# A change to a kernel

A Trainium2 kernel in raw Bass. Each change is traced through the code before it is run; then its result is given, and at the end why.

## The inputs

From the reference program:

~~~python
D_MODEL = 1024
BATCH = 1
SEQ = 4096
DEPTH = 1
N_Q_HEADS = 8
N_KV_HEADS = 2
HEAD_DIM = D_MODEL // 16
ATTN_WIDTH = N_Q_HEADS * HEAD_DIM
KV_WIDTH = N_KV_HEADS * HEAD_DIM
WINDOW = 128
BLOCK = 128
POOL_WIDTH = D_MODEL // 2
POOL_WINDOWS = (2, 4, 8, 16)
N_POOL_GROUPS = 4
POOL_GROUP = POOL_WIDTH // N_POOL_GROUPS
IN_WIDTH = ATTN_WIDTH + 2 * KV_WIDTH + ATTN_WIDTH + 2 * POOL_WIDTH + 2 * D_MODEL
EPS = 1e-6
NEG_INF = -1e30
kernel_name = "hybrid_gated_swa_pool_encoder"
_drawn_inputs = setup_inputs
def setup_inputs(seed: int = 0) -> dict:
    key = jax.random.key(seed)
    ks = jax.random.split(key, 11)
    f32 = jnp.float32
    x = jax.random.normal(ks[0], (BATCH, SEQ, D_MODEL), f32)
    norm_g = 1.0 + 0.1 * jax.random.normal(ks[1], (DEPTH, D_MODEL), f32)
    w_in = jax.random.normal(ks[2], (DEPTH, D_MODEL, IN_WIDTH), f32) * D_MODEL ** -0.5
    attn_sink = jax.random.normal(ks[3], (DEPTH, N_Q_HEADS), f32)
    pool_w = jax.random.normal(ks[4], (DEPTH, N_POOL_GROUPS, POOL_GROUP, POOL_GROUP), f32) * POOL_GROUP ** -0.5
    pool_scale = 1.0 + 0.1 * jax.random.normal(ks[5], (DEPTH, POOL_WIDTH), f32)
    w_branch_a = jax.random.normal(ks[6], (DEPTH, ATTN_WIDTH, D_MODEL), f32) * ATTN_WIDTH ** -0.5
    w_branch_b = jax.random.normal(ks[7], (DEPTH, POOL_WIDTH, D_MODEL), f32) * POOL_WIDTH ** -0.5
    w_out = jax.random.normal(ks[8], (DEPTH, D_MODEL, D_MODEL), f32) * D_MODEL ** -0.5
    final_norm_g = 1.0 + 0.1 * jax.random.normal(ks[9], (D_MODEL,), f32)
    return {"x": x, "norm_g": norm_g, "w_in": w_in, "attn_sink": attn_sink,
            "pool_w": pool_w, "pool_scale": pool_scale, "w_branch_a": w_branch_a,
            "w_branch_b": w_branch_b, "w_out": w_out, "final_norm_g": final_norm_g}
def setup_inputs(seed=0):
    import zlib
    import numpy as np
    out = dict(_drawn_inputs(seed))
    spreads = {}
    factors = {'attn_sink': 6.813}
    for name, (base, spread) in spreads.items():
        noise = np.random.default_rng([zlib.crc32(name.encode()), seed]).standard_normal(out[name].shape)
        drawn = base * np.exp(spread * noise) if base else spread * noise
        out[name] = __import__('jax').numpy.asarray(drawn.astype(out[name].dtype))
    for name, factor in factors.items():
        out[name] = (out[name] * factor).astype(out[name].dtype)
    return out
~~~

## The kernel

This version passes the check below. Parts that the changes do not touch are left out, as marked.

~~~python
from contextlib import ExitStack
import concourse.bass as bass
from concourse import mybir
F32 = mybir.dt.float32
F32R = mybir.dt.float32r
BF16 = mybir.dt.bfloat16
ALU = mybir.AluOpType
ACT = mybir.ActivationFunctionType
P = 128
D = 1024
S = 4096
HD = 64
NH = 8
G = 4
WINDOWS = (2, 4, 8, 16)
NG = len(WINDOWS)
EPS = 1e-6
MASKED = -1e30
T = 512
NB = T // P
CHUNKS = S // T
LAST = CHUNKS - 1
KD = D // P
HW = T + P
KW = T + 2 * P
LEFT = 8
UW = LEFT + HW
FRESH = LEFT + P
UNITS = 2 * NB
HEAD_TILES = [("k", 0), ("v", 0)] + [("q", j) for j in range(4)] + [("za", j) for j in range(4)]
STEPS = [[("u", 0)], [("zb", 0)], [("u", 1)], [("zb", 1), ("mix", 0)], [("u", 2)],
         [("zb", 2), ("mix", 1)], [("u", 3)], [("zb", 3), ("mix", 2)], [("ga", 0)]]
GATE_TILES = [("gb", 0), ("mix", 3)] + [(k, j) for j in range(KD) for k in ("ga", "gb", "ab")][2:]
OUT_TILES = [("out", i) for i in range(8)]
TILES = HEAD_TILES + [t for s in STEPS for t in s] + GATE_TILES + OUT_TILES
NW = len(TILES)
SPLITS = 3
RAWS = 2
INDEX = {t: w for w, t in enumerate(TILES)}
DENSE = [t for t in TILES if t[0] not in ("mix", "ab", "out")]
DVE_LAST = [t for t in DENSE if t[0] in ("k", "q", "za", "zb")]
ACT_LAST = [t for t in DENSE if t[0] in ("v", "u", "ga", "gb")]
assert NW % SPLITS == 0 and NW % RAWS == 0 and len(DENSE) % 2 == 0
def cols_of(kind):
    return P if kind == "mix" else D
def build(nc, x, w_in_t, w_ab_t, w_out_t, pool_w, attn_sink, pool_scale, norm_g, final_g, out):
    with ExitStack() as ctx:
        def sb(name, shape, dt=F32):
            return ctx.enter_context(nc.sbuf_tensor(name, shape, dt))
        def sem(name):
            return ctx.enter_context(nc.semaphore(name))
        h_hi = sb("h_hi", [P, KD, HW], F32R)
        h_lo = sb("h_lo", [P, KD, HW], F32R)
        qa = [sb(f"qa{kv}", [P, 4, T], F32R) for kv in range(2)]
        po_hi = sb("po_hi", [P, NG, T], F32R)
        po_lo = sb("po_lo", [P, NG, T], F32R)
# ... lines 57 to 62 left out
        sums = sb("sums", [P, 2, T + 16])
# ... lines 64 to 79 left out
        row_sum = sb("row_sum", [P, 2, G])
# ... lines 81 to 87 left out
        za = arena_f[:, 3 * D:5 * D].rearrange("p (j t) -> p j t", j=4)
        zb = arena_f[:, 5 * D:6 * D].rearrange("p (j t) -> p j t", j=2)
# ... lines 90 to 92 left out
        prod = sb("prod", [P, G, P])
# ... lines 94 to 96 left out
        pooled_hi = arena_r[:, 6 * T:7 * T]
        pooled_lo = arena_r[:, 7 * T:8 * T]
        mg_hi = [arena_r[:, j * 2 * T:j * 2 * T + T] for j in range(KD)]
        mg_lo = [arena_r[:, j * 2 * T + T:(j + 1) * 2 * T] for j in range(KD)]
        bank = [ctx.enter_context(nc.psum_tensor(f"bank{i}", [P, T], F32)) for i in range(8)]
        mix_bank, pv_bank, t_bank = bank[1], bank[2], bank[3:6]
# ... lines 103 to 122 left out
        exp_done = sem("exp_done")
        den_done = sem("den_done")
        norm_done = sem("norm_done")
        pt_done = sem("pt_done")
        pt_hi_done = sem("pt_hi_done")
        pt_lo_done = sem("pt_lo_done")
        pv_done = sem("pv_done")
        low_read = sem("low_read")
        pv_read = sem("pv_read")
        prod_done = sem("prod_done")
        at_hi_done = sem("at_hi_done")
        at_lo_done = sem("at_lo_done")
        sum_step = sem("sum_step")
        pooled_f = sem("pooled_f")
        edge_done = sem("edge_done")
        pooled_h = sem("pooled_h")
        pooled_l = sem("pooled_l")
        po_hi_done = sem("po_hi_done")
        po_lo_done = sem("po_lo_done")
# ... lines 142 to 159 left out
        y_sq = sem("y_sq")
        y_ms = sem("y_ms")
        y_rstd = sem("y_rstd")
        y_norm = sem("y_norm")
        stored = [sem(f"stored{m}") for m in range(NB)]
        N_CONST = 4
        AHEAD = NB + 1
        def count(c, per, i, unit=1):
            value = (c * per + i) * unit
            return max(value, 0) if isinstance(c, int) else value
        def last_read(c, t, back=0):
            if t in DVE_LAST:
                return dve_read, count(c, len(DVE_LAST), DVE_LAST.index(t) + 1 - back * len(DVE_LAST))
            return act_read, count(c, len(ACT_LAST), ACT_LAST.index(t) + 1 - back * len(ACT_LAST))
        def dense_bank(t):
            return bank[6 + DENSE.index(t) % 2]
        def fresh(c):
            return T - P if is_last(c) else T
        def is_first(c):
            return isinstance(c, int) and c == 0
        def is_last(c):
            return isinstance(c, int) and c == LAST
        def key_tiles(c, b):
            lo = 1 if is_first(c) and b == 0 else 0
            hi = 2 if is_last(c) and b == NB - 1 else 3
            return lo, hi
        def over_chunks(eng, chunk):
            chunk(0)
            with eng.Fori(1, LAST) as c:
                chunk(c)
            chunk(LAST)
        def signals(lo, hi, kt):
            return 2 if (lo == 1 and kt == 1) or (hi == 2 and kt == 1) else 1
        def pooled_at(g):
            return sums[:, 1 - g % 2, 0:T]
        block = ctx.enter_context(nc.Block())
        @block.sync
        def _(sp):
            def load_weight(c, w):
                kind, j = TILES[w]
                n = cols_of(kind)
                at = {"q": 0, "k": 4, "v": 5, "za": 6, "u": 10, "zb": 14, "ga": 18, "gb": 26}
                src = (pool_w[j] if kind == "mix" else w_ab_t[j] if kind == "ab" else
                       w_out_t[j] if kind == "out" else w_in_t[at[kind] + j])
                sp.wait_ge(split_lo, count(c, NW, w + 1 - RAWS))
                sp.dma_start(raw[:, w % RAWS, 0:n], src).then_inc(raw_in[w % RAWS], 16)
            def load_rows(c, m):
                if m < 2:
                    sp.wait_ge(merged_l, count(c, KD, KD))
                else:
                    sp.wait_ge(x_turned, count(c, NB, AHEAD + m - 1))
                slot = m % 2
                tile = (c * NB + AHEAD + m) % (S // P)
                sp.dma_start(xn[:, slot, :], x[bass.ds(tile * P, P), :]).then_inc(x_in[slot], 16)
            def chunk(c):
                for w in range(NW):
                    if w == INDEX[("ga", 2)]:
                        sp.wait_ge(pt_done, count(c, 3 * UNITS, 3 * UNITS))
                        sp.wait_ge(prod_done, count(c, UNITS, UNITS))
                        sp.wait_ge(po_lo_done, count(c, NG, NG))
                        for m in range(NB):
                            sp.dma_start(y[:, m, :], x[bass.ds(c * T + m * P, P), :])\
                              .then_inc(res_in[m], 16)
                    if not is_last(c):
                        if w == INDEX[("out", 4)]:
                            load_rows(c, 0)
                            load_rows(c, 1)
                        if w == INDEX[("out", 7)]:
                            load_rows(c, 2)
                    if not (is_first(c) and w < RAWS):
                        load_weight(c, w)
                if not is_last(c):
                    load_rows(c, 3)
            for i in range(AHEAD):
                sp.dma_start(xn[:, i, :], x[i * P:(i + 1) * P, :]).then_inc(x_first[i], 16)
                if i < RAWS:
                    load_weight(0, i)
            over_chunks(sp, chunk)
            for m in range(NB):
                sp.wait_ge(stored[m], 16 * CHUNKS)
        @block.gpsimd
        def _(pool):
            nc.gpsimd.memset(ident[:, :], 0.0).then_inc(s_made, 1)
            nc.gpsimd.memset(eps[:, :], EPS).then_inc(s_made, 1)
            nc.gpsimd.memset(minus_half[:, :], -0.5).then_inc(s_made, 1)
# ... lines 245 to 248 left out
            def rstd_of(c, per, i, col, sq, ms_sem, rs_sem):
                pool.wait_ge(sq, count(c, per, i))
                nc.gpsimd.tensor_tensor(ms[:, col:col + 1], ssq[:, col:col + 1], eps[:, :],
                                        ALU.add).then_inc(ms_sem, 1)
                pool.wait_ge(ms_sem, count(c, per, i))
                nc.gpsimd.tensor_tensor(rstd[:, col:col + 1], ms[:, col:col + 1], minus_half[:, :],
                                        ALU.pow).then_inc(rs_sem, 1)
# ... lines 256 to 258 left out
            nc.gpsimd.iota(dist, pattern=[[-1, 3 * P]], base=P, channel_multiplier=1,
                           allow_small_or_imprecise_dtypes=True).then_inc(s_made, 1)
            nc.gpsimd.iota(recip[:, :], pattern=[[1, 16]], base=1, channel_multiplier=0,
                           allow_small_or_imprecise_dtypes=True).then_inc(s_made, 1)
            nc.gpsimd.iota(recip_down[:, :], pattern=[[-1, 16]], base=16, channel_multiplier=0,
                           allow_small_or_imprecise_dtypes=True).then_inc(s_made, 1)
            for i in range(2, AHEAD):
                rstd_of(0, 0, i + 1, 4 + i, x_sq, x_ms, x_rstd)
            pool.wait_ge(s_cdve, 8)
            nc.gpsimd.affine_select(out=bias[:, :, :], in_=bias[:, :, :], compare_op=ALU.is_ge, fill=MASKED,
                                    base=0, pattern=[[0, NH], [1, 3 * P]], channel_multiplier=-1)\
                     .then_inc(s_made, 1)
            pool.wait_ge(s_made, 9)
            nc.gpsimd.affine_select(out=bias[:, :, :], in_=bias[:, :, :], compare_op=ALU.is_ge, fill=MASKED,
                                    base=2 * P, pattern=[[0, NH], [-1, 3 * P]], channel_multiplier=1)\
                     .then_inc(s_made, 1)
            def chunk(c):
                if is_last(c):
                    pool.wait_ge(kvu_moved, 5 * LAST)
                    end = LEFT + T
                    nc.gpsimd.memset(u[:, :, end:end + LEFT], 0.0).then_inc(s_made, 1)
                    pool.wait_ge(s_made, 11)
                done = 0
                for g, win in enumerate(WINDOWS):
                    a = LEFT - win // 2
                    step, width, src = 1, T + win - 2, u[:, g, a:a + T + win - 1]
                    pool.wait_ge(*last_read(c, ("u", g)))
                    if g:
                        pool.wait_ge(pooled_l, count(c, NG, g))
                    else:
                        pool.wait_ge(y_sq, count(c, NB, 0))
                        pool.wait_ge(pooled_l, count(c, NG, 0))
                    which = 0
                    while True:
                        dst = sums[:, which, 0:width]
                        if step > 1:
                            pool.wait_ge(sum_step, count(c, 10, done))
                        nc.gpsimd.tensor_tensor(dst, src[:, 0:width], src[:, step:step + width],
                                                ALU.add).then_inc(sum_step, 1)
                        done += 1
                        step *= 2
                        if step == win:
                            break
                        src, which, width = sums[:, which, :], 1 - which, width - step
                if not is_last(c):
                    for m in range(NB):
                        rstd_of(c, NB, AHEAD + m + 1, 4 + m % 2, x_sq, x_ms, x_rstd)
                for m in range(NB):
                    rstd_of(c, NB, m + 1, m, y_sq, y_ms, y_rstd)
            over_chunks(pool, chunk)
        @block.scalar
        def _(act):
            def split(c, w):
                if w >= NW and is_last(c):
                    return
                n = cols_of(TILES[w % NW][0])
                act.wait_ge(raw_in[w % RAWS], count(c, NW // RAWS, w // RAWS + 1, 16))
                act.wait_ge(tile_done, count(c, NW, w - SPLITS + 1))
                nc.scalar.activation(w_hi[:, w % SPLITS, 0:n], raw[:, w % RAWS, 0:n],
                                     ACT.Copy).then_inc(split_hi, 1)
            def rows_square(c, per, i, slot):
                if per:
# ... lines 321 to 352 left out
            def evacuate(c, t):
                kind, j = t
                src = dense_bank(t)
                act.wait_ge(tile_done, count(c, NW, INDEX[t] + 1))
                n = fresh(c)
                if kind == "k":
                    act.wait_ge(kvu_moved, count(c, 5, 0))
                    for kv in range(2):
                        rows = slice(kv * HD, (kv + 1) * HD)
                        for to in (slice(0, HD), slice(HD, P)):
                            ins = nc.scalar.activation(k_hi[kv][to, 2 * P:2 * P + n], src[rows, 0:n],
                                                       ACT.Copy)
                            if is_first(c):
                                ins = nc.scalar.activation(k_hi[kv][to, P:2 * P], bank[0][rows, 0:P],
                                                           ACT.Copy)
                    ins.then_inc(hi_kq, 1)
                elif kind == "v":
                    ins = nc.scalar.activation(v_t[:, 0:n], src[:, 0:n], ACT.Copy)
                    if is_first(c):
                        ins = nc.scalar.activation(v_t[:, T:T + P], bank[1][:, 0:P], ACT.Copy)
                    ins.then_inc(act_read, 1)
                elif kind == "q":
                    act.wait_ge(tile_done, count(c, NW, INDEX[("ab", KD - 1)] + 1 - NW))
                    for kv in range(2):
                        rows = slice(kv * HD, (kv + 1) * HD)
                        ins = nc.scalar.activation(qa[kv][rows, j, :], src[rows, :], ACT.Copy,
                                                   scale=HD ** -0.5)
                    ins.then_inc(hi_kq, 1)
                elif kind == "za":
                    if j == 0:
                        for m in range(NB):
                            act.wait_ge(stored[m], count(c, 1, 0, 16))
                    nc.scalar.activation(za[:, j, :], src[:, :], ACT.Tanh, scale=0.5).then_inc(tanh_z, 1)
                elif kind == "zb":
                    if j >= 2:
                        act.wait_ge(po_lo_done, count(c, NG, j - 1))
                    nc.scalar.activation(zb[:, j % 2, :], src[:, :], ACT.Tanh, scale=0.5)\
                      .then_inc(tanh_z, 1)
                elif kind == "u":
                    act.wait_ge(kvu_moved, count(c, 5, 0))
                    ins = nc.scalar.activation(u[:, j, FRESH:FRESH + n], src[:, 0:n], ACT.Copy)
                    if is_first(c):
                        ins = nc.scalar.activation(u[:, j, LEFT:FRESH], pv_bank[:, 0:P], ACT.Copy)
                    ins.then_inc(act_read, 1)
                elif kind in ("ga", "gb"):
                    if j < 2:
                        act.wait_ge(pt_done, count(c, 3 * UNITS, 3 * UNITS))
                    else:
                        act.wait_ge(merged_l, count(c, KD, j - 1))
                    nc.scalar.activation(gate[:, j % 2, "ab".index(kind[1]), :], src[:, :], ACT.Tanh,
                                         scale=0.5).then_inc(act_read, 1)
            def exps(c, n):
                b, kv = divmod(n, 2)
                lo, hi = key_tiles(c, b)
                act.wait_ge(neg_done, count(c, UNITS, n + 1))
                for j in range(G):
                    pj = p[:, n % 2, j, lo * P:hi * P]
                    nc.scalar.activation(pj, pj, ACT.Exp, bias=minus_max[:, n % 2, j:j + 1],
                                         accum_out=row_sum[:, n % 2, j:j + 1])
                act.wait_ge(sink_in, count(c, UNITS, n + 1))
                nc.scalar.activation(sink_term[:, n % 2, :], sink_term[:, n % 2, :],
                                     ACT.Exp).then_inc(exp_done, 1)
# ... lines 415 to 421 left out
            def take_low(c, n):
                b, kv = divmod(n, 2)
                act.wait_ge(pv_done, count(c, UNITS, n + 1))
                act.wait_ge(at_lo_done, count(c, NB, b))
                nc.scalar.activation(prod[kv * HD:(kv + 1) * HD, :, :],
                                     pv_bank[HD:P, :].rearrange("p (j q) -> p j q", j=G),
                                     ACT.Copy).then_inc(low_read, 1)
            def v_hi_of(c):
                nt = fresh(c) // P
                act.wait_ge(v_turned, count(c, 1, 1))
                act.wait_ge(kvu_moved, count(c, 5, 0))
                ins = nc.scalar.activation(
                    v[:, 2:2 + nt, :, 0, :],
                    t_bank[0][:, 0:nt * P].rearrange("p (b v f) -> p b v f", v=2, f=HD), ACT.Copy)
                if is_first(c):
                    ins = nc.scalar.activation(
                        v[:, 1, :, 0, :], t_bank[1][:, 0:P].rearrange("p (v f) -> p v f", v=2), ACT.Copy)
                ins.then_inc(v_hi_done, 1)
            def merge_hi(c, j):
                act.wait_ge(merged_f, count(c, KD, j + 1))
                nc.scalar.activation(mg_hi[j], gate[:, j % 2, 0, :], ACT.Copy).then_inc(merged_h, 1)
            def attention_hi(c, b):
                act.wait_ge(prod_done, count(c, UNITS, 2 * b + 2))
                nc.scalar.activation(qa[0][:, :, b * P:(b + 1) * P], prod[:, :, :],
                                     ACT.Copy).then_inc(at_hi_done, 1)
            def pooled_his(c, g):
                act.wait_ge(pooled_f, count(c, NG, g + 1))
                act.wait_ge(tile_done, count(c, NW, INDEX[("mix", g - 1)] + 1 if g else 0))
                nc.scalar.activation(pooled_hi, pooled_at(g), ACT.Copy).then_inc(pooled_h, 1)
            def pool_out_hi(c, g):
                act.wait_ge(mix_read, count(c, NG, g + 1))
                nc.scalar.activation(po_hi[:, g, :], zb[:, g % 2, :], ACT.Copy).then_inc(po_hi_done, 1)
            def finish(c, tiles):
                for t in sorted(tiles, key=lambda t: t[0] != "mix"):
                    if t[0] == "mix":
                        pool_out_hi(c, t[1])
                    elif t[0] == "ab":
                        merge_hi(c, t[1])
                    elif t[0] != "out":
                        evacuate(c, t)
                for t in tiles:
                    split(c, INDEX[t] + SPLITS)
            def chunk(c):
                for t in HEAD_TILES[:-1]:
                    finish(c, [t])
                    if t == ("q", 1):
                        v_hi_of(c)
                for s, tiles in enumerate(STEPS):
                    finish(c, STEPS[s - 1] if s else HEAD_TILES[-1:])
                    if s:
                        pt_his(c, s - 1)
                    if s >= 3 and s % 2 == 1:
                        attention_hi(c, (s - 3) // 2)
                    if s < UNITS:
                        exps(c, s)
                    if s:
                        take_low(c, s - 1)
                    if s >= 2 and s % 2 == 0:
                        pooled_his(c, s // 2 - 1)
                attention_hi(c, NB - 1)
                finish(c, STEPS[-1])
                finish(c, GATE_TILES[:2])
                for t in GATE_TILES[2:]:
                    finish(c, [t])
                w = INDEX[("out", 0)]
                for i in range(8):
                    split(c, w + SPLITS)
                    w += 1
                    if not is_last(c):
                        if 2 <= i < 6:
                            if i == 2:
                                act.wait_ge(h_moved, count(c, 2, 2))
                            rows_hi(c, NB, AHEAD + i - 1, P + (i - 2) * P)
                        if i in (0, 1, 3, 4):
                            m = (0, 1, None, 2, 3)[i]
                            rows_square(c, NB, AHEAD + m + 1, m % 2)
                for m in range(NB):
                    act.wait_ge(y_done, count(c, 8, NB + m + 1))
                    act.wait_ge(y_sq, count(c, NB, m))
                    nc.scalar.activation(junk, y[:, m, :], ACT.Square, scale=D ** -0.5,
                                         accum_out=ssq[:, m:m + 1]).then_inc(y_sq, 1)
                for m in range(NB):
                    act.wait_ge(y_norm, count(c, NB, m + 1))
                    act.dma_start(out[bass.ds(c * T + m * P, P), :], y[:, m, :]).then_inc(stored[m], 16)
            over_chunks(act, chunk)
        @block.vector
        def _(dve):
            def split(c, w):
                if w >= NW and is_last(c):
                    return
                n = cols_of(TILES[w % NW][0])
                dve.wait_ge(split_hi, count(c, NW, w + 1))
                nc.vector.tensor_tensor(w_lo[:, w % SPLITS, 0:n], raw[:, w % RAWS, 0:n],
                                        w_hi[:, w % SPLITS, 0:n].bitcast(F32),
                                        ALU.subtract).then_inc(split_lo, 1)
            def rows_norm(c, per, i, slot):
                dve.wait_ge(x_rstd, count(c, per, i))
                nc.vector.scalar_tensor_tensor(xn[:, slot, :], xn[:, slot, :], rstd[:, 4 + slot:5 + slot],
                                               g_norm[:, :], ALU.mult, ALU.mult).then_inc(x_norm, 1)
            def rows_lo(c, per, i, at, b=4):
                dve.wait_ge(h_hi_done, count(c, per, i))
# ... lines 523 to 550 left out
            def evacuate(c, t):
                kind, j = t
                src = dense_bank(t)
                n = fresh(c)
                if kind == "k":
                    dve.wait_ge(hi_kq, count(c, 5, 1))
                    for kv in range(2):
                        rows = slice(kv * HD, (kv + 1) * HD)
                        ins = nc.vector.tensor_tensor(
                            k_lo[rows, 2 * P:2 * P + n], src[rows, 0:n],
                            k_hi[kv][rows, 2 * P:2 * P + n].bitcast(F32), ALU.subtract)
                        if is_first(c):
                            ins = nc.vector.tensor_tensor(
                                k_lo[rows, P:2 * P], bank[0][rows, 0:P],
                                k_hi[kv][rows, P:2 * P].bitcast(F32), ALU.subtract)
                    ins.then_inc(dve_read, 1)
                elif kind == "q":
                    dve.wait_ge(hi_kq, count(c, 5, j + 2))
                    for kv in range(2):
                        rows, to = slice(kv * HD, (kv + 1) * HD), slice((1 - kv) * HD, (2 - kv) * HD)
                        ins = nc.vector.scalar_tensor_tensor(
                            qa[kv][to, j, :], src[rows, :], HD ** -0.5, qa[kv][rows, j, :].bitcast(F32),
                            ALU.mult, ALU.subtract)
                    ins.then_inc(dve_read, 1)
                elif kind in ("za", "zb"):
                    dst = za[:, j, :] if kind == "za" else zb[:, j % 2, :]
                    dve.wait_ge(tanh_z, count(c, 8, (0 if kind == "za" else 4) + j + 1))
                    nc.vector.scalar_tensor_tensor(dst, dst, 1.0, src[:, :], ALU.add,
                                                   ALU.mult).then_inc(dve_read, 1)
            def maxima(c, n, heads):
                b, kv = divmod(n, 2)
                lo, hi = key_tiles(c, b)
                for j in heads:
                    dve.wait_ge(qk_done, count(c, 4 * UNITS, 4 * n + j + 1))
                    if j == 0:
                        dve.wait_ge(pt_done, count(c, 3 * UNITS, 3 * (n - 1)))
                    nc.vector.memset(waiter[:, n % 2, j:j + 1], 0.0)
                    nc.vector.tensor_tensor_reduce(
                        p[:, n % 2, j, lo * P:hi * P], bank[j % 2][:, lo * P:hi * P],
                        bias[:, kv * G + j, lo * P:hi * P], 1.0, -3.0e38, ALU.add, ALU.max,
                        row_max[:, n % 2, j:j + 1]).then_inc(max_done, 1)
            def shift(c, n):
                kv = n % 2
                dve.wait_ge(max_done, count(c, 4 * UNITS, 4 * n + 4))
                nc.vector.scalar_tensor_tensor(minus_max[:, n % 2, :], row_max[:, n % 2, :], -1.0,
                                               minus_sink[:, kv * G:kv * G + G], ALU.mult,
                                               ALU.min).then_inc(neg_done, 1)
                dve.wait_ge(neg_done, count(c, UNITS, n + 1))
                nc.vector.tensor_tensor(sink_term[:, n % 2, :], sink[:, kv * G:kv * G + G],
                                        minus_max[:, n % 2, :], ALU.add).then_inc(sink_in, 1)
            def normalise(c, n):
                lo, hi = key_tiles(c, n // 2)
                dve.wait_ge(exp_done, count(c, UNITS, n + 1))
                nc.vector.tensor_tensor(row_sum[:, n % 2, :], row_sum[:, n % 2, :],
                                        sink_term[:, n % 2, :], ALU.add).then_inc(den_done, 1)
                dve.wait_ge(den_done, count(c, 2 * UNITS, 2 * n + 1))
                nc.vector.reciprocal(row_sum[:, n % 2, :], row_sum[:, n % 2, :]).then_inc(den_done, 1)
                dve.wait_ge(den_done, count(c, 2 * UNITS, 2 * n + 2))
                for j in range(G):
                    pj = p[:, n % 2, j, lo * P:hi * P]
                    ins = nc.vector.tensor_scalar(pj, pj, row_sum[:, n % 2, j:j + 1], 0.5, ALU.mult,
                                                  ALU.mult)
                ins.then_inc(norm_done, 1)
            def pt_los(c, n):
                lo, hi = key_tiles(c, n // 2)
                for kt in range(lo, hi):
                    dve.wait_ge(pt_hi_done, count(c, 3 * UNITS, 3 * n + kt + 1))
                    nc.vector.tensor_tensor(pt_lo[kt], t_bank[kt][:, :], pt_hi[kt].bitcast(F32),
                                            ALU.subtract).then_inc(pt_lo_done, signals(lo, hi, kt))
            def product(c, n):
                b, kv = divmod(n, 2)
                rows = slice(kv * HD, (kv + 1) * HD)
                dve.wait_ge(low_read, count(c, UNITS, n + 1))
                nc.vector.tensor_tensor(prod[rows, :, :],
                                        pv_bank[0:HD, :].rearrange("p (j q) -> p j q", j=G),
                                        prod[rows, :, :], ALU.add).then_inc(pv_read, 1)
                dve.wait_ge(pv_read, count(c, UNITS, n + 1))
                nc.vector.tensor_tensor(prod[rows, :, :], prod[rows, :, :],
                                        za[rows, :, b * P:(b + 1) * P], ALU.mult).then_inc(prod_done, 1)
            def attention_lo(c, b):
                dve.wait_ge(at_hi_done, count(c, NB, b + 1))
                nc.vector.tensor_tensor(qa[1][:, :, b * P:(b + 1) * P], prod[:, :, :],
                                        qa[0][:, :, b * P:(b + 1) * P].bitcast(F32),
                                        ALU.subtract).then_inc(at_lo_done, 1)
            def pooled(c, g):
                win = WINDOWS[g]
                total = sums[:, g % 2, :]
                here = u[:, g, LEFT:LEFT + T]
                dve.wait_ge(sum_step, count(c, 10, (g + 1) * (g + 2) // 2))
                lo = win // 2 if is_first(c) else 0
                hi = T - (win // 2 - 1) if is_last(c) else T
                ends = []
                if lo:
                    ends.append((slice(0, lo), recip[:, win // 2 - 1:win - 1]))
                if hi < T:
                    ends.append((slice(hi, T), recip_down[:, 16 - win + 1:16 - win // 2]))
                for cols, r in ends:
                    nc.vector.tensor_tensor(total[:, cols], total[:, cols], r, ALU.mult)\
                      .then_inc(edge_done, 1)
                    edges[0] += 1
                    dve.wait_ge(edge_done, edges[0])
                    nc.vector.tensor_tensor(pooled_at(g)[:, cols], total[:, cols], here[:, cols],
                                            ALU.subtract)
                nc.vector.scalar_tensor_tensor(pooled_at(g)[:, lo:hi], total[:, lo:hi], 1.0 / win,
                                               here[:, lo:hi], ALU.mult, ALU.subtract)\
                  .then_inc(pooled_f, 1)
            edges = [0]
            def pooled_los(c, g):
                dve.wait_ge(pooled_h, count(c, NG, g + 1))
                nc.vector.tensor_tensor(pooled_lo, pooled_at(g), pooled_hi.bitcast(F32),
                                        ALU.subtract).then_inc(pooled_l, 1)
            def gate_mixed(c, g):
                dve.wait_ge(tile_done, count(c, NW, INDEX[("mix", g)] + 1))
                nc.vector.scalar_tensor_tensor(zb[:, g % 2, :], mix_bank[:, :],
                                               half_scale[:, g:g + 1], zb[:, g % 2, :], ALU.mult,
                                               ALU.mult).then_inc(mix_read, 1)
            def pool_out_lo(c, g):
                dve.wait_ge(po_hi_done, count(c, NG, g + 1))
                nc.vector.tensor_tensor(po_lo[:, g, :], zb[:, g % 2, :], po_hi[:, g, :].bitcast(F32),
                                        ALU.subtract).then_inc(po_lo_done, 1)
            def merge(c, j):
                dve.wait_ge(tile_done, count(c, NW, INDEX[("ab", j)] + 1))
                dve.wait_ge(*last_read(c, ("gb", j)))
                for a in range(2):
                    gt = gate[:, j % 2, a, :]
                    nc.vector.scalar_tensor_tensor(gt, gt, 1.0, bank[2 * (j % 2) + a][:, :], ALU.add,
                                                   ALU.mult).then_inc(gated, 1)
                dve.wait_ge(gated, count(c, 2 * KD, 2 * j + 2))
                nc.vector.tensor_tensor(gate[:, j % 2, 0, :], gate[:, j % 2, 0, :], gate[:, j % 2, 1, :],
                                        ALU.add).then_inc(merged_f, 1)
                dve.wait_ge(merged_h, count(c, KD, j + 1))
                nc.vector.tensor_tensor(mg_lo[j], gate[:, j % 2, 0, :], mg_hi[j].bitcast(F32),
                                        ALU.subtract).then_inc(merged_l, 1)
            def carry_kvu(c):
                dve.wait_ge(pv_done, count(c, UNITS, UNITS))
                dve.wait_ge(sum_step, count(c, 10, 10))
                for t in (*k_hi, k_lo):
                    nc.vector.tensor_copy(t[:, 0:2 * P], t[:, T:T + 2 * P].bitcast(F32))\
# ... lines 689 to 702 left out
                        v[:, 1, :, 0, :].bitcast(F32), ALU.subtract)
                ins.then_inc(v_lo_done, 1)
            def finish(c, tiles):
                for t in sorted(tiles, key=lambda t: t[0] != "mix"):
                    if t[0] == "mix":
                        pool_out_lo(c, t[1])
                    elif t[0] == "ab":
                        merge(c, t[1])
                    elif t[0] != "out":
                        evacuate(c, t)
                for t in tiles:
                    split(c, INDEX[t] + SPLITS)
            def chunk(c):
# ... lines 716 to 719 left out
                for s, tiles in enumerate(STEPS):
# ... lines 721 to 727 left out
                        maxima(c, s, range(2, G))
                        shift(c, s)
                    finish(c, STEPS[s - 1] if s else HEAD_TILES[-1:])
                    if s >= 3 and s % 2 == 1:
                        attention_lo(c, (s - 3) // 2)
                    if s < UNITS:
                        normalise(c, s)
                    if s >= 2 and s % 2 == 0:
                        pooled(c, s // 2 - 1)
                    if s:
                        product(c, s - 1)
                    if s >= 2 and s % 2 == 0:
                        pooled_los(c, s // 2 - 1)
                attention_lo(c, NB - 1)
                finish(c, STEPS[-1])
                gate_mixed(c, NG - 1)
                finish(c, GATE_TILES[:2])
# ... lines 745 to 749 left out
                for i in range(8):
                    if i == 0 and not is_last(c):
                        dve.wait_ge(tile_done, count(c, NW, INDEX[("ab", KD - 1)] + 1))
                        for t in (h_hi, h_lo):
                            nc.vector.tensor_copy(t[:, :, 0:P], t[:, :, T:T + P].bitcast(F32))\
# ... lines 755 to 783 left out
        def _(pe):
# ... lines 785 to 791 left out
            def h_at(k, lo, n):
                return h_hi[:, k, lo:lo + n], h_lo[:, k, lo:lo + n]
# ... lines 794 to 831 left out
            def scores(c, n, heads):
# ... lines 833 to 836 left out
                if n == 0:
                    pe.wait_ge(*last_read(c, ("q", 3)))
                for j in heads:
                    if j == 1 and n >= 4 and n % 2 == 0:
                        pe.wait_ge(mix_read, count(c, NG, (n - 2) // 2))
                    pe.wait_ge(max_done, count(c, 4 * UNITS, 4 * n + j - 1))
                    queries = slice(b * P, (b + 1) * P)
# ... lines 844 to 846 left out
                    nc.tensor.matmul(dst, qa[kv][rows, j, queries], k_lo[rows, keys], start=False,
                                     stop=True).then_inc(qk_done, 1)
            def turn_p(c, n):
                lo, hi = key_tiles(c, n // 2)
                pe.wait_ge(norm_done, count(c, UNITS, n + 1))
                for kt in range(lo, hi):
                    pe.wait_ge(pt_lo_done, count(c, 3 * UNITS, 3 * (n - 1) + kt + 1))
                    for j in range(G):
                        ins = nc.tensor.transpose(t_bank[kt][:, j * P:(j + 1) * P],
                                                  p[:, n % 2, j, kt * P:(kt + 1) * P], ident[:, :])
                    ins.then_inc(pt_done, signals(lo, hi, kt))
            def values(c, n):
                b, kv = divmod(n, 2)
                lo, hi = key_tiles(c, b)
                pe.wait_ge(pv_read, count(c, UNITS, n))
                if is_first(c):
                    pe.wait_ge(*last_read(c, ("u", n // 2)))
                if n == 0:
                    pe.wait_ge(v_lo_done, count(c, 1, 1))
# ... lines 866 to 871 left out
                ins.then_inc(pv_done, 1)
            def mix(c, g):
                w = INDEX[("mix", g)]
                pe.wait_ge(split_lo, count(c, NW, w + 1))
# ... lines 876 to 917 left out
            def chunk(c):
                if is_first(c):
                    pe.wait_ge(h_lo_done, AHEAD)
                else:
                    pe.wait_ge(h_lo_done, count(c, NB, AHEAD))
                for t in HEAD_TILES:
                    dense(c, t)
                    if t == ("q", 1):
                        turn_v(c)
                for s, tiles in enumerate(STEPS):
                    if s < UNITS:
                        scores(c, s, range(0, 2))
                    dense(c, tiles[0], range(0, 2))
                    if s:
                        turn_p(c, s - 1)
                    if s < UNITS:
                        scores(c, s, range(2, G))
                    dense(c, tiles[0], range(2, 7))
                    if s:
                        values(c, s - 1)
                    dense(c, tiles[0], range(7, KD))
                    if len(tiles) > 1:
                        mix(c, tiles[1][1])
                for t in GATE_TILES:
                    if t[0] == "ab":
                        branches(c, t[1])
                    elif t[0] == "mix":
                        mix(c, t[1])
                    else:
                        dense(c, t)
                for i in range(8):
                    output(c, i)
                    if 2 <= i < 6 and not is_last(c):
                        turn_rows(c, NB, AHEAD + i - 1, (i - 2) % 2)
            over_chunks(pe, chunk)
def kernel(x, norm_g, w_in, attn_sink, pool_w, pool_scale, w_branch_a, w_branch_b, w_out, final_norm_g):
# ... lines 954 to 956 left out
    def lay(a):
        return np.ascontiguousarray(a)
# ... lines 959 to 963 left out
    ab = np.concatenate([np.asarray(w_branch_a)[0][heads], np.asarray(w_branch_b)[0]])
# ... lines 965 to 973 left out
    ap = {k: nc.dram_tensor(k, a.shape, mybir.dt.from_np(a.dtype), kind="ExternalInput").ap()
          for k, a in arrays.items()}
    out = nc.dram_tensor("out", (S, D), F32, kind="ExternalOutput").ap()
# ... lines 977 to 981 left out
~~~

## The check

Each version is built for the chip and then run in the instruction-level simulator with its race detector on. The run must end, and the outputs must be finite and agree with the reference within bounds. A version can fail by a data race, a semaphore race, a deadlock, NaN or inf, wrong values, a read of memory that it has not written, or a refusal by the build. The simulator fills memory that was never written with NaN and refuses most reads of bytes that still belong to an earlier tile.

## Change 1, to the kernel above

~~~diff
--- before.py
+++ after.py
@@ -123,6 +123,7 @@
         exp_done = sem("exp_done")
         den_done = sem("den_done")
         norm_done = sem("norm_done")
+        norm_act = sem("norm_act")
         pt_done = sem("pt_done")
         pt_hi_done = sem("pt_hi_done")
         pt_lo_done = sem("pt_lo_done")
@@ -272,34 +273,65 @@
             nc.gpsimd.affine_select(out=bias[:, :, :], in_=bias[:, :, :], compare_op=ALU.is_ge, fill=MASKED,
                                     base=2 * P, pattern=[[0, NH], [-1, 3 * P]], channel_multiplier=1)\
                      .then_inc(s_made, 1)
+            def window_sums(c, g):
+                win = WINDOWS[g]
+                a = LEFT - win // 2
+                step, width, src = 1, T + win - 2, u[:, g, a:a + T + win - 1]
+                pool.wait_ge(*last_read(c, ("u", g)))
+                if g:
+                    pool.wait_ge(pooled_l, count(c, NG, g))
+                else:
+                    pool.wait_ge(y_sq, count(c, NB, 0))
+                    pool.wait_ge(pooled_l, count(c, NG, 0))
+                which, done = 0, g * (g + 1) // 2
+                while True:
+                    dst = sums[:, which, 0:width]
+                    if step > 1:
+                        pool.wait_ge(sum_step, count(c, 10, done))
+                    nc.gpsimd.tensor_tensor(dst, src[:, 0:width], src[:, step:step + width],
+                                            ALU.add).then_inc(sum_step, 1)
+                    done += 1
+                    step *= 2
+                    if step == win:
+                        break
+                    src, which, width = sums[:, which, :], 1 - which, width - step
+            def gate_output(c, n):
+                b, kv = divmod(n, 2)
+                rows = slice(kv * HD, (kv + 1) * HD)
+                pool.wait_ge(pv_read, count(c, UNITS, n + 1))
+                nc.gpsimd.tensor_tensor(prod[rows, :, :], prod[rows, :, :],
+                                        za[rows, :, b * P:(b + 1) * P], ALU.mult).then_inc(prod_done, 1)
+            def attention_lo(c, b):
+                pool.wait_ge(at_hi_done, count(c, NB, b + 1))
+                nc.gpsimd.tensor_tensor(qa[1][:, :, b * P:(b + 1) * P], prod[:, :, :],
+                                        qa[0][:, :, b * P:(b + 1) * P].bitcast(F32),
+                                        ALU.subtract).then_inc(at_lo_done, 1)
+            def pooled_lo_of(c, g):
+                pool.wait_ge(pooled_h, count(c, NG, g + 1))
+                nc.gpsimd.tensor_tensor(pooled_lo, pooled_at(g), pooled_hi.bitcast(F32),
+                                        ALU.subtract).then_inc(pooled_l, 1)
+            def pool_out_lo(c, g):
+                pool.wait_ge(po_hi_done, count(c, NG, g + 1))
+                nc.gpsimd.tensor_tensor(po_lo[:, g, :], zb[:, g % 2, :], po_hi[:, g, :].bitcast(F32),
+                                        ALU.subtract).then_inc(po_lo_done, 1)
             def chunk(c):
                 if is_last(c):
                     pool.wait_ge(kvu_moved, 5 * LAST)
                     end = LEFT + T
                     nc.gpsimd.memset(u[:, :, end:end + LEFT], 0.0).then_inc(s_made, 1)
                     pool.wait_ge(s_made, 11)
-                done = 0
-                for g, win in enumerate(WINDOWS):
-                    a = LEFT - win // 2
-                    step, width, src = 1, T + win - 2, u[:, g, a:a + T + win - 1]
-                    pool.wait_ge(*last_read(c, ("u", g)))
-                    if g:
-                        pool.wait_ge(pooled_l, count(c, NG, g))
-                    else:
-                        pool.wait_ge(y_sq, count(c, NB, 0))
-                        pool.wait_ge(pooled_l, count(c, NG, 0))
-                    which = 0
-                    while True:
-                        dst = sums[:, which, 0:width]
-                        if step > 1:
-                            pool.wait_ge(sum_step, count(c, 10, done))
-                        nc.gpsimd.tensor_tensor(dst, src[:, 0:width], src[:, step:step + width],
-                                                ALU.add).then_inc(sum_step, 1)
-                        done += 1
-                        step *= 2
-                        if step == win:
-                            break
-                        src, which, width = sums[:, which, :], 1 - which, width - step
+                for s in range(1, len(STEPS)):
+                    if s >= 3 and s % 2 == 1:
+                        attention_lo(c, (s - 3) // 2)
+                    if s % 2 == 1 and s // 2 < NG:
+                        window_sums(c, s // 2)
+                    if s >= 4 and s % 2 == 0:
+                        pool_out_lo(c, (s - 4) // 2)
+                    gate_output(c, s - 1)
+                    if s % 2 == 0:
+                        pooled_lo_of(c, s // 2 - 1)
+                attention_lo(c, NB - 1)
+                pool_out_lo(c, NG - 1)
                 if not is_last(c):
                     for m in range(NB):
                         rstd_of(c, NB, AHEAD + m + 1, 4 + m % 2, x_sq, x_ms, x_rstd)
@@ -425,7 +457,14 @@
                 act.wait_ge(at_lo_done, count(c, NB, b))
                 nc.scalar.activation(prod[kv * HD:(kv + 1) * HD, :, :],
                                      pv_bank[HD:P, :].rearrange("p (j q) -> p j q", j=G),
-                                     ACT.Copy).then_inc(low_read, 1)
+                                     ACT.Copy, scale=0.5).then_inc(low_read, 1)
+            def normalise(c, n):
+                lo, hi = key_tiles(c, n // 2)
+                act.wait_ge(den_done, count(c, 2 * UNITS, 2 * n + 2))
+                for j in range(2, G):
+                    pj = p[:, n % 2, j, lo * P:hi * P]
+                    ins = nc.scalar.activation(pj, pj, ACT.Copy, scale=row_sum[:, n % 2, j:j + 1])
+                ins.then_inc(norm_act, 1)
             def v_hi_of(c):
                 nt = fresh(c) // P
                 act.wait_ge(v_turned, count(c, 1, 1))
@@ -461,9 +500,16 @@
                         evacuate(c, t)
                 for t in tiles:
                     split(c, INDEX[t] + SPLITS)
+            def store(c):
+                for m in range(NB):
+                    act.wait_ge(y_norm, count(c, NB, m + 1 - NB))
+                    act.dma_start(out[bass.ds(c * T - T + m * P, P), :], y[:, m, :])\
+                       .then_inc(stored[m], 16)
             def chunk(c):
                 for t in HEAD_TILES[:-1]:
                     finish(c, [t])
+                    if t == ("v", 0) and not is_first(c):
+                        store(c)
                     if t == ("q", 1):
                         v_hi_of(c)
                 for s, tiles in enumerate(STEPS):
@@ -476,6 +522,8 @@
                         exps(c, s)
                     if s:
                         take_low(c, s - 1)
+                    if s < UNITS:
+                        normalise(c, s)
                     if s >= 2 and s % 2 == 0:
                         pooled_his(c, s // 2 - 1)
                 attention_hi(c, NB - 1)
@@ -500,10 +548,8 @@
                     act.wait_ge(y_sq, count(c, NB, m))
                     nc.scalar.activation(junk, y[:, m, :], ACT.Square, scale=D ** -0.5,
                                          accum_out=ssq[:, m:m + 1]).then_inc(y_sq, 1)
-                for m in range(NB):
-                    act.wait_ge(y_norm, count(c, NB, m + 1))
-                    act.dma_start(out[bass.ds(c * T + m * P, P), :], y[:, m, :]).then_inc(stored[m], 16)
             over_chunks(act, chunk)
+            store(CHUNKS)
         @block.vector
         def _(dve):
             def split(c, w):
@@ -606,10 +652,9 @@
                 dve.wait_ge(den_done, count(c, 2 * UNITS, 2 * n + 1))
                 nc.vector.reciprocal(row_sum[:, n % 2, :], row_sum[:, n % 2, :]).then_inc(den_done, 1)
                 dve.wait_ge(den_done, count(c, 2 * UNITS, 2 * n + 2))
-                for j in range(G):
+                for j in range(2):
                     pj = p[:, n % 2, j, lo * P:hi * P]
-                    ins = nc.vector.tensor_scalar(pj, pj, row_sum[:, n % 2, j:j + 1], 0.5, ALU.mult,
-                                                  ALU.mult)
+                    ins = nc.vector.tensor_scalar(pj, pj, row_sum[:, n % 2, j:j + 1], None, ALU.mult)
                 ins.then_inc(norm_done, 1)
             def pt_los(c, n):
                 lo, hi = key_tiles(c, n // 2)
@@ -617,21 +662,12 @@
                     dve.wait_ge(pt_hi_done, count(c, 3 * UNITS, 3 * n + kt + 1))
                     nc.vector.tensor_tensor(pt_lo[kt], t_bank[kt][:, :], pt_hi[kt].bitcast(F32),
                                             ALU.subtract).then_inc(pt_lo_done, signals(lo, hi, kt))
-            def product(c, n):
-                b, kv = divmod(n, 2)
-                rows = slice(kv * HD, (kv + 1) * HD)
+            def output_sum(c, n):
+                rows = slice(n % 2 * HD, (n % 2 + 1) * HD)
                 dve.wait_ge(low_read, count(c, UNITS, n + 1))
-                nc.vector.tensor_tensor(prod[rows, :, :],
-                                        pv_bank[0:HD, :].rearrange("p (j q) -> p j q", j=G),
-                                        prod[rows, :, :], ALU.add).then_inc(pv_read, 1)
-                dve.wait_ge(pv_read, count(c, UNITS, n + 1))
-                nc.vector.tensor_tensor(prod[rows, :, :], prod[rows, :, :],
-                                        za[rows, :, b * P:(b + 1) * P], ALU.mult).then_inc(prod_done, 1)
-            def attention_lo(c, b):
-                dve.wait_ge(at_hi_done, count(c, NB, b + 1))
-                nc.vector.tensor_tensor(qa[1][:, :, b * P:(b + 1) * P], prod[:, :, :],
-                                        qa[0][:, :, b * P:(b + 1) * P].bitcast(F32),
-                                        ALU.subtract).then_inc(at_lo_done, 1)
+                nc.vector.scalar_tensor_tensor(prod[rows, :, :],
+                                               pv_bank[0:HD, :].rearrange("p (j q) -> p j q", j=G), 0.5,
+                                               prod[rows, :, :], ALU.mult, ALU.add).then_inc(pv_read, 1)
             def pooled(c, g):
                 win = WINDOWS[g]
                 total = sums[:, g % 2, :]
@@ -655,19 +691,11 @@
                                                here[:, lo:hi], ALU.mult, ALU.subtract)\
                   .then_inc(pooled_f, 1)
             edges = [0]
-            def pooled_los(c, g):
-                dve.wait_ge(pooled_h, count(c, NG, g + 1))
-                nc.vector.tensor_tensor(pooled_lo, pooled_at(g), pooled_hi.bitcast(F32),
-                                        ALU.subtract).then_inc(pooled_l, 1)
             def gate_mixed(c, g):
                 dve.wait_ge(tile_done, count(c, NW, INDEX[("mix", g)] + 1))
                 nc.vector.scalar_tensor_tensor(zb[:, g % 2, :], mix_bank[:, :],
                                                half_scale[:, g:g + 1], zb[:, g % 2, :], ALU.mult,
                                                ALU.mult).then_inc(mix_read, 1)
-            def pool_out_lo(c, g):
-                dve.wait_ge(po_hi_done, count(c, NG, g + 1))
-                nc.vector.tensor_tensor(po_lo[:, g, :], zb[:, g % 2, :], po_hi[:, g, :].bitcast(F32),
-                                        ALU.subtract).then_inc(po_lo_done, 1)
             def merge(c, j):
                 dve.wait_ge(tile_done, count(c, NW, INDEX[("ab", j)] + 1))
                 dve.wait_ge(*last_read(c, ("gb", j)))
@@ -703,12 +731,10 @@
                         v[:, 1, :, 0, :].bitcast(F32), ALU.subtract)
                 ins.then_inc(v_lo_done, 1)
             def finish(c, tiles):
-                for t in sorted(tiles, key=lambda t: t[0] != "mix"):
-                    if t[0] == "mix":
-                        pool_out_lo(c, t[1])
-                    elif t[0] == "ab":
+                for t in tiles:
+                    if t[0] == "ab":
                         merge(c, t[1])
-                    elif t[0] != "out":
+                    elif t[0] not in ("mix", "out"):
                         evacuate(c, t)
                 for t in tiles:
                     split(c, INDEX[t] + SPLITS)
@@ -728,17 +754,12 @@
                         maxima(c, s, range(2, G))
                         shift(c, s)
                     finish(c, STEPS[s - 1] if s else HEAD_TILES[-1:])
-                    if s >= 3 and s % 2 == 1:
-                        attention_lo(c, (s - 3) // 2)
                     if s < UNITS:
                         normalise(c, s)
                     if s >= 2 and s % 2 == 0:
                         pooled(c, s // 2 - 1)
                     if s:
-                        product(c, s - 1)
-                    if s >= 2 and s % 2 == 0:
-                        pooled_los(c, s // 2 - 1)
-                attention_lo(c, NB - 1)
+                        output_sum(c, s - 1)
                 finish(c, STEPS[-1])
                 gate_mixed(c, NG - 1)
                 finish(c, GATE_TILES[:2])
@@ -849,6 +870,7 @@
             def turn_p(c, n):
                 lo, hi = key_tiles(c, n // 2)
                 pe.wait_ge(norm_done, count(c, UNITS, n + 1))
+                pe.wait_ge(norm_act, count(c, UNITS, n + 1))
                 for kt in range(lo, hi):
                     pe.wait_ge(pt_lo_done, count(c, 3 * UNITS, 3 * (n - 1) + kt + 1))
                     for j in range(G):
~~~

### Trace

1. Hunks in order.
- New semaphore `norm_act`.
- GpSimd gains `window_sums` (the old loop, with `done = g*(g+1)//2`), `gate_output` (`prod`, `za`; waits `pv_read`, increments `prod_done`), `attention_lo` (`qa[1]`, `prod`, `qa[0]`), `pooled_lo_of` (`pooled_lo`, `sums`), `pool_out_lo` (`po_lo`, `zb`, `po_hi`), and a new order over steps s = 1..8.
- ScalarE: `take_low` gets `scale=0.5`; a new `normalise` scales heads 2 and 3 of `p` and increments `norm_act`.
- ScalarE: the `out` DMAs move to `store(c)` after tile ("v", 0) of the next chunk, plus `store(CHUNKS)` at the end.
- VectorE: `normalise` covers heads 0 and 1 without the 0.5; `product` becomes `output_sum` (scale 0.5, add); the three moved functions and their calls are removed.
- TensorE: `turn_p` also waits `norm_act`.

2. Counts. `done` starts at 0, 1, 3, 6 for g = 0..3 and the groups take 1, 2, 3, 4 adds, total 10, which agrees with `count(c, 10, ...)`. The loop calls `window_sums` at s = 1, 3, 5, 7; `attention_lo` b = 0, 1, 2 at s = 3, 5, 7 and b = 3 after; `pool_out_lo` g = 0, 1, 2 at s = 4, 6, 8 and g = 3 after; `gate_output` n = 0..7; `pooled_lo_of` g = 0..3 at s = 2, 4, 6, 8. Each semaphore keeps its total per chunk: 4, 4, 8, 4.

3. Legality. The Trainium skill, "PSUM — Partial Sum Buffer", bars GpSimd from PSUM. The moved operands `prod`, `za`, `qa`, `sums`, `pooled_*`, `po_*`, `zb` are all SBUF. `output_sum` has one PSUM tensor input, `pv_bank[0:HD]`, and one SBUF input. GpSimd now writes float32r outputs (`qa[1]`, `po_lo`, `pooled_lo`); the Trainium skill does not say whether a GpSimd compute instruction may, so this stays open as a possible refusal.

4. Values. The factor 0.5 leaves `p` and lands on both halves of the PV result: `take_low` gives 0.5·low and `output_sum` gives 0.5·high plus that. The product is linear in `p`, so `prod` is unchanged.

5. ScalarE `normalise`. It waits `den_done >= 16c + 2n + 2`, the reciprocal, which follows `exp_done` through VectorE. `turn_p` waits both `norm_done` and `norm_act`. The next write of `row_sum` slot n % 2 is `exps(n+2)`, which waits `neg_done`; `shift` sets it after `maxima(n+2)`, which waits `pt_done >= 3(n+1)`, i.e. `turn_p(n)`, which waited `norm_act(n)`. The same chain guards `p`. Slot reuse is ordered.

6. `prod`. Unit n: `take_low` → `low_read` → `output_sum` → `pv_read` → `gate_output` → `prod_done` → `attention_hi` → `at_hi_done` → `attention_lo`. `take_low` for block b waits `at_lo_done >= 4c + b`, so the earlier reads are finished. Every link has its semaphore.

7. Store. `count(c, NB, m+1-NB)` at c = 1 gives 1..4, with rows `m*P` of chunk 0. At c = 8 it gives 29..32, rows 3584 onward. The first `za` evacuation waits `stored[m] >= 16c`, and `store(c)` is issued earlier in the same queue, after ("v", 0). `stored[m]` ends at 7·16 + 16 = 128 = `16 * CHUNKS`. The store is consistent.

8. Deadlock across the new queue order? GpSimd at s = 3 waits `at_hi_done >= 1`; ScalarE's `attention_hi(0)` at s = 3 waits `prod_done >= 2`, from `gate_output(1)` at GpSimd s = 2, which needs VectorE `output_sum(1)` at s = 2, after `pooled(0)`, which needs `window_sums(0)` from GpSimd s = 1. ScalarE `take_low(2)` at s = 3 needs `attention_lo(0)`, first in GpSimd s = 3; before it stands `pooled_lo_of(0)`, needing `pooled_his(0)` from ScalarE s = 2. `pool_out_lo(0)` at s = 4 needs ScalarE `finish(STEPS[3])` at s = 4. ScalarE evacuates ("zb", 2) at s = 6 and waits `po_lo_done >= 1`, given at GpSimd s = 4. All waits point backwards; no cycle appears.

9. Does `sums` stay ordered? The removed `pooled_los(g-1)` stood on VectorE before `pooled(g)`. `pooled(g)` writes `pooled_at(g)` = slot `1 - g % 2`, and waits `sum_step` of `window_sums(g)`, which begins with `pooled_l >= 4c + g`, the completion of `pooled_lo_of(g-1)`. That wait carries the order. `pooled_his(g)` overwrites `pooled_hi` after `pooled_f`, downstream of the same wait.

10. Does `zb` stay ordered? `pool_out_lo(g)` reads `zb[:, g % 2]`. ScalarE's tanh for j ≥ 2 waits `po_lo_done >= 4c + j - 1`, covering g = j − 2. For j = 0 and 1 there is no such wait, so the last readers g = 2, 3 of the previous chunk need another chain. `branches`, which would consume `po_lo`, is left out. The sync queue waits `po_lo_done >= 4c + 4` before weight ("ga", 2), and every later weight load, split and `tile_done` follows from it. The next chunk's tanh waits `tile_done`, which closes the question.

11. Cross-chunk writers of `qa` and the arena. `attention_lo(3)` writes `qa[1]`; the next `q` evacuation on ScalarE waits `tile_done` of the last ("ab") tile of the previous chunk, and VectorE follows through `hi_kq`. On GpSimd `attention_lo(3)` precedes `pool_out_lo(3)`. The wait on `at_lo_done` in `branches` is left out. `attention_lo(b)` overwrites query columns of block b after `at_hi_done`, which follows `pv_done` of unit 2b+1 and hence its scores.

12. What did the old VectorE order protect for `mg_hi`/`mg_lo`? `pooled_hi` and `pooled_lo` are `arena_r[:, 6T:8T]`, exactly `mg_hi[3]` and `mg_lo[3]`. `merge(3)` waits `tile_done` of ("ab", 3), later than mix(3), which consumes `pooled_lo`. Backwards, `pooled_lo_of(0)` writes after `pooled_h`, which follows the new chunk's u tile, after the previous output matmuls. `za` at 3D..5D = 6T..10T would overlap if `arena_f` and `arena_r` were one buffer; the passing code keeps both live together, so they are distinct regions, and their definitions are left out. `za` reads in `gate_output` finish before the residual load through `prod_done >= 8c + 8`.

13. Is `za` written before GpSimd reads it? VectorE evacuates ("za", 3) at s = 0 with `dve_read`. Before the change the reader was VectorE itself. Now `gate_output(0)` waits only `pv_read`, incremented by a later VectorE instruction. The TensorE ("zb", 0) tile reuses the bank of ("za", 3), and it starts before `values(0)`. VectorE `normalise(0)` waits `den_done`, its own later increments; the Trainium skill, "PSUM — Partial Sum Buffer", calls the VectorE queue strict FIFO and ties updates to completion, so `pv_read` follows the `za` writes. The same reasoning covers `zb`, where `gate_mixed` and `mix_read` lead to `po_hi_done`.

14. Carry. `carry_kvu` waits `sum_step >= 10c + 10`, given at GpSimd s = 7. VectorE's `pooled(3)` reads `u` earlier on the same engine. The last-chunk memset keeps its waits.

15. Weighing. Counts, values and wait directions hold. Two risks remain: a refusal of float32r outputs on GpSimd, and a race through a line left out. The riskiest new access is GpSimd's in-place multiply of `prod` by `za`, closed by `pool.wait_ge(pv_read, ...)` and `act.wait_ge(at_lo_done, ...)`. The forecast is a pass.

Verdict before the run: it passes the check (chance of passing: 66 in 100).

### Result

The version failed with a data race.

~~~text
RaceCondition: Serialization hazard (Pool instruction with Q7 core 0 reading SBUF partitions 64-79 then Pool instruction with Q7 core 4 reading SBUF partitions 64-79): the earlier instruction is Pool instruction #28 and engine Pool is only synchronized with Pool instructions through #26 when the current instruction issues; two Q7 cores both reading, or both writing, the same 16 SBUF partitions at the same time can corrupt data and hang the Pool engine (seen on trn2 hardware). Make the Pool engine wait for the earlier instruction's completion before it issues the current one.
Earlier instruction:
I-655 :  PL TensorTensor wait:S[pv_read]>=2 out=[dt.float32@prod_set+32768:[[512, 64], [1, 512]]] in=[dt.float32@prod_set+32768:[[512, 64], [1, 512]], dt.float32@arena_f_set+396288:[[6144, 64], [512, 4], [1, 128]]] op=AluOpType.mult  update:S[prod_done]++1
Current instruction:
I-657 :  PL TensorTensor wait:S[pooled_h]>=1 out=[dt.float32r@arena_r_set+3584:[[8192, 128], [1, 512]]] in=[dt.float32@sums_set+528:[[1056, 128], [1, 512]], dt.float32@arena_r_set+3072:[[8192, 128], [1, 512]]] op=AluOpType.subtract  update:S[pooled_l]++1
~~~

## Trying a fix

The message names two Pool reads of partitions 64-79. I-655 is `gate_output(c, 1)`: its `rows` start at 64, and the Q7 cores are counted from that start, so core 0 takes 64-79. I-657 is `pooled_lo_of(c, 0)`, over 128 partitions, where core 4 takes them. It waits only `pooled_h`, which does not depend on `prod_done`; Pool is known finished through #26, not #28. Moving the gate multiply to GpSimd set this off. Every odd unit needs a completion wait after it. The reverse order has the same slip: `pool_out_lo` for g = 0, 1, 2 directly precedes units 3, 5, 7, whose `pv_read` does not depend on its completion. A wait at the end of each helper covers all such pairs; other full-width neighbours reach the odd units through `pooled_l`, `sum_step` or `at_lo_done`.

~~~diff
--- before.py
+++ after.py
@@ -302,4 +302,6 @@
                 nc.gpsimd.tensor_tensor(prod[rows, :, :], prod[rows, :, :],
                                         za[rows, :, b * P:(b + 1) * P], ALU.mult).then_inc(prod_done, 1)
+                if kv:
+                    pool.wait_ge(prod_done, count(c, UNITS, n + 1))
             def attention_lo(c, b):
                 pool.wait_ge(at_hi_done, count(c, NB, b + 1))
@@ -315,4 +317,5 @@
                 nc.gpsimd.tensor_tensor(po_lo[:, g, :], zb[:, g % 2, :], po_hi[:, g, :].bitcast(F32),
                                         ALU.subtract).then_inc(po_lo_done, 1)
+                pool.wait_ge(po_lo_done, count(c, NG, g + 1))
             def chunk(c):
                 if is_last(c):
~~~

Each odd unit is finished before the next Pool instruction issues, and `pool_out_lo` is finished before the odd unit behind it. Both waits name counts that the instruction just issued supplies, so they add no cycle, and the next increment follows the wait in the same queue. The remaining risk is a second fault hidden behind this one, such as a left-out reader of `y`, or the final `rstd_of` work of a chunk not being ordered before unit 1. A pass is more likely. Chance of passing: 80 in 100.

The patched version passed the check.

The run confirms that the patched version passes; it was not run on a chip. The patch cures the reported pair and keeps the whole change, but GpSimd can no longer overlap an odd unit or `pool_out_lo` with its next instruction. The `po_lo_done` hunk was not tested alone, and for g = 3 no odd unit follows directly. That `rstd_of` and the set-up instructions are finished before unit 1 rests on `sum_step`: `window_sums(0)` follows them in the GpSimd queue, VectorE waits for it in `pooled(0)`, and `output_sum(1)`, whose `pv_read` unit 1 waits for, comes after.

## Why change 1 failed

The rule is the message's own: two Q7 cores must not both read, or both write, the same 16 partitions at once, even on different tensors. The Trainium skill, "GPSIMD Engine Reference", agrees that consecutive Pool instructions are no barrier between cores. Before the change both instructions ran on VectorE, which has no Q7 cores. On trn2 this has been seen to corrupt data and hang the engine; whether the cores meet depends on timing.

The trace in hindsight. No step compared the partition ranges of neighbouring GpSimd instructions. Step 3 tested the memory (the operands "are all SBUF") and the output dtype, not the partitions. Step 6 closed with "Every link has its semaphore", which holds for the bytes of `prod` alone. Step 8 walked the GpSimd queue for deadlock only. Step 15 named the right instruction but called it "closed by `pool.wait_ge(pv_read, ...)` and `act.wait_ge(at_lo_done, ...)`". Those waits order it against other accesses to `prod`, not against `pooled_lo_of` and `pool_out_lo` beside it in the GpSimd queue.

The assumption was that GpSimd instructions on different tensors need no mutual order. The order listed in step 2 already gave the neighbours: at even s an odd unit stands between `pool_out_lo` (from s = 4) and `pooled_lo_of`.

The counts in steps 2, 5 and 7 recount correctly. The float32r refusal feared in step 3 did not occur: the patched version keeps the float32r outputs on GpSimd and passes.

To carry over. When an instruction moves to GpSimd, work out which core takes which partitions, counted from the start partition of each operand, and compare that with the GpSimd instructions before and after it. Where two different cores would both read, or both write, the same 16 partitions, the later instruction must issue only after the earlier one has completed, by a wait of its own or an explicit drain, or through a chain of waits, even when the tensors differ.
